# A change to a kernel

A Trainium2 kernel in raw Bass. Each change is traced through the code before it is run; then its result is given, and at the end why.

## The inputs

From the reference program:

~~~python
D_MODEL = 1024
BATCH = 1
SEQ = 512
DEPTH = 2
CTX_LEN = 256
GRID_W = 64
N_EVEN = (DEPTH + 1) // 2
N_ODD = DEPTH // 2
N_MOD = 9
D_FF = 2816
NORM_EPS = 1e-6
NEG_INF = -1e30
ROPE_BASE = 10000.0
NA_HEADS = 8
NA_HD = 64
NA_WIN_H = 8
NA_WIN_W = 16
NA_QB_W = 16
NA_KB_W = NA_QB_W + NA_WIN_W
NA_PROJ = 3 * NA_HEADS * NA_HD
DN_HEADS = 4
DN_DK = 128
DN_DV = 128
DN_CONV = 5
DN_CHUNK = 64
DN_QKV = DN_HEADS * (2 * DN_DK + DN_DV)
DN_PROJ = DN_QKV + DN_HEADS * DN_DV + 4 * DN_HEADS
EVEN_PROJ = NA_PROJ + DN_PROJ
EVEN_MIX_W = NA_HEADS * NA_HD + DN_HEADS * DN_DV
SWA_HEADS = 16
SWA_KV_HEADS = 4
SWA_HD = 64
SWA_WINDOW = 128
SWA_BLOCK = 128
ODD_PROJ = (SWA_HEADS + 2 * SWA_KV_HEADS) * SWA_HD
ODD_MIX_W = SWA_HEADS * SWA_HD
kernel_name = "hybrid_na_deltanet_swa_prefix_dit"
_drawn_inputs = setup_inputs
def setup_inputs(seed: int = 0) -> dict:
    key = jax.random.key(seed)
    ks = jax.random.split(key, 20)
    f32 = jnp.float32
    def nrm(k, shape, fan_in, gain=1.0):
        return jax.random.normal(k, shape, f32) * (gain * fan_in ** -0.5)
    dt = jnp.exp(jax.random.uniform(ks[14], (N_EVEN, 2, DN_HEADS), f32, math.log(1e-3), math.log(1e-1)))
    return {
        "x": jax.random.normal(ks[0], (BATCH, SEQ, D_MODEL), f32),
        "c": jax.random.normal(ks[1], (BATCH, D_MODEL), f32),
        "ctx": jax.random.normal(ks[2], (BATCH, CTX_LEN, D_MODEL), f32),
        "c_ctx": jax.random.normal(ks[3], (D_MODEL,), f32),
        "ada_w": nrm(ks[4], (DEPTH, D_MODEL, N_MOD * D_MODEL), D_MODEL, 0.5),
        "ada_b": 0.02 * jax.random.normal(ks[5], (DEPTH, N_MOD * D_MODEL), f32),
        "norm_g": 1.0 + 0.02 * jax.random.normal(ks[6], (DEPTH, 3, D_MODEL), f32),
        "ffn_w_up": nrm(ks[7], (DEPTH, 2, D_MODEL, 2 * D_FF), D_MODEL),
        "ffn_w_down": nrm(ks[8], (DEPTH, 2, D_FF, D_MODEL), D_FF),
        "even_w_in": nrm(ks[9], (N_EVEN, D_MODEL, EVEN_PROJ), D_MODEL),
        "even_w_out": nrm(ks[10], (N_EVEN, EVEN_MIX_W, D_MODEL), EVEN_MIX_W),
        "na_rpb": 0.1 * jax.random.normal(ks[11], (N_EVEN, NA_HEADS, 2 * NA_WIN_H - 1, 2 * NA_WIN_W - 1), f32),
        "dn_conv_w": nrm(ks[12], (N_EVEN, DN_CONV, DN_QKV), DN_CONV),
        "dn_a_log": jnp.log(jax.random.uniform(ks[13], (N_EVEN, 2, DN_HEADS), f32, 1.0, 16.0)),
        "dn_dt_bias": dt + jnp.log(-jnp.expm1(-dt)),
        "dn_norm_w": 1.0 + 0.02 * jax.random.normal(ks[15], (N_EVEN, DN_DV), f32),
        "odd_w_in": nrm(ks[16], (N_ODD, D_MODEL, ODD_PROJ), D_MODEL),
        "odd_w_out": nrm(ks[17], (N_ODD, ODD_MIX_W, D_MODEL), ODD_MIX_W),
        "swa_sink": jax.random.normal(ks[18], (N_ODD, SWA_HEADS), f32),
        "final_norm_g": 1.0 + 0.02 * jax.random.normal(ks[19], (D_MODEL,), f32),
    }
def setup_inputs(seed=0):
    import zlib
    import numpy as np
    out = dict(_drawn_inputs(seed))
    spreads = {}
    factors = {'norm_g': 7.243,
     'na_rpb': 23.609,
     'dn_norm_w': 8.0,
     'swa_sink': 8.0,
     'final_norm_g': 8.127}
    for name, (base, spread) in spreads.items():
        noise = np.random.default_rng([zlib.crc32(name.encode()), seed]).standard_normal(out[name].shape)
        drawn = base * np.exp(spread * noise) if base else spread * noise
        out[name] = __import__('jax').numpy.asarray(drawn.astype(out[name].dtype))
    for name, factor in factors.items():
        out[name] = (out[name] * factor).astype(out[name].dtype)
    return out
~~~

## The kernel

This version passes the check below. Parts that the changes do not touch are left out, as marked.

~~~python
import numpy as np
import concourse.bass as bass
from concourse import mybir
from contextlib import ExitStack
D = 1024
T_LAT, T_CTX = 512, 256
T = T_LAT + T_CTX
P = 128
KD = D // P
DEPTH = 2
N_MOD = 9
D_FF = 2816
# ... lines 13 to 17 left out
HD = 64
GRID_W, ROWS = 64, T_LAT // 64
# ... lines 20 to 22 left out
RAW_SLOTS, SPLIT_SLOTS = 4, 3
# ... lines 24 to 26 left out
RAW_LEAD = 2
FUSED = 3
NEG = -1e30
# ... lines 30 to 33 left out
TU = T + 2
# ... lines 35 to 61 left out
    over([i for i, x in enumerate(items) if x[0] in ("gate", "up", "down") and x[1:3] == (0, 1)][:-2],
         ada_chunks(1, range(N_MOD)))
    return plan
def schedule(mixers=True):
# ... lines 66 to 72 left out
    s += late(5, ffn_products(1, 1)) + [("norm", 6)]
    return s
# ... lines 75 to 80 stand in the diff
def attention_products(units):
    items = []
# ... lines 83 to 122 left out
    order = [("proj", 1, w, i) for w, n in (("k", 2), ("q", 8)) for i in range(n)]
# ... lines 124 to 143 left out
def build(nc, a, out, items):
# ... lines 145 to 147 left out
    slot_of = {x: n for n, (x, _, _) in enumerate(slots)}
    slot_at = np.concatenate([[0], np.cumsum([P * k * w for _, k, w in slots])]).tolist()
    number = {x: i for i, x in enumerate(items)}
# ... lines 151 to 156 left out
    glu_no = {x[1:]: i for i, x in enumerate([x for x in items if x[0] == "up"])}
    no = {kind: {x: i for i, x in enumerate([x for x in items if x[0] == kind])} for kind in {x[0] for x in items}}
# ... lines 159 to 162 left out
    proj_order = [x for x in items if x[0] == "proj" and x[1] == 0]
# ... lines 164 to 166 left out
    for x in items:
        if x[0] in RESIDUAL:
            residuals.append(x)
        elif x[0] == "norm" and residuals:
            for i, y in enumerate(residuals[-KD:]):
                squares[y] = (norm_no[x], i)
# ... lines 173 to 179 stand in the diff
    ahead = {m: [x for x in late_items if norm_of(x) == m and number[x] < number[("norm", m)]] for m in LATE_NORMS}
    put_off = {x for m in LATE_NORMS for x in ahead[m]}
    late_proj = {l: [x for x in late_items if x[0] == "proj" and x[1] == l] for l in range(DEPTH)}
    fused = ahead[0]
    with ExitStack() as ctx:
        def sb(name, shape, dt=f32):
            return ctx.enter_context(nc.sbuf_tensor(name, shape, dt))
        def sem(name):
            return ctx.enter_context(nc.semaphore(name))
        h = sb("h", [P, KD, T])
        raw = [sb(f"raw{i}", [P, KD * P]) for i in range(RAW_SLOTS)]
# ... lines 191 to 195 left out
        norm_g = sb("norm_g", [P, DEPTH * 3 + 1, KD])
        mod = sb("mod", [P, DEPTH, N_MOD, KD, 2])
# ... lines 198 to 204 left out
        sq = [sb(f"sq{i}", [P, TU]) for i in range(2)]
        c_cols, c_gate, scale_one = sb("c_cols", [P, KD, 2]), sb("c_gate", [P, KD, 2]), sb("scale_one", [P, KD])
        sumsq = sb("sumsq", [P, T])
        std = sb("std", [P, T])
        rstd = sb("rstd", [P, TU])
# ... lines 210 to 217 left out
        uh = ub("uh", [P, KD, TU], f32r)
        ul = ub("ul", [P, KD, TU], f32r)
# ... lines 220 to 224 left out
        ah = fb("ah", [P, KD, TU], f32r)
        al = fb("al", [P, KD, TU], f32r)
        sg = [fb(f"sg{i}", [P, TU]) for i in range(2)]
        af = [fb(f"af{i}", [P, TU]) for i in range(2)]
        ada_product = fb("ada_product", [P, D])
        guard.close()
# ... lines 231 to 237 stand in the diff
                                               for n in ("ab", "g", "beta", "gc", "eg", "nbe", "kdec", "egl"))
        sp_a, sp_e, ea = db("sp_a", [P, STEPS, 8]), db("sp_e", [P, STEPS, 8]), db("ea", [P, 8])
# ... lines 240 to 243 left out
        nv = vb("nv", [P, 4, T])
# ... lines 245 to 265 left out
        dE, dEM, dEQ, dA, dAT, dQS = ([wb(f"{n}{i}", [P, 4, P]) for i in range(4)] for n in ("dE", "dEM", "dEQ", "dA", "dAT", "dQS"))
        guard.close()
        dX, dY, dN, dQK = dEM, dE, dA, dEQ
# ... lines 269 to 275 left out
        m8 = ada_w[2][:, 0:6 * P].rearrange("p (b r c k) -> p b r c k", b=3, r=ROWS, c=4)
        bias_raw = [ada_w[i][:, 0:4 * P].rearrange("p (a r c k) -> p a r c k", a=2, r=ROWS, c=4) for i in range(2)]
        bias_out = [ada_w[i][:, 4 * P:8 * P] for i in range(2)]
        bias = [ada_w[i][:, :].rearrange("p (a k) -> p a k", a=2) for i in range(3)]
        wmask = [ada_w[i][:, 0:w] for i, w in enumerate((4 * P, 5 * P, 4 * P))]
# ... lines 281 to 286 left out
        x_loaded, c_loaded, const_loaded = [sem(f"x_loaded{i}") for i in range(KD)], sem("c_loaded"), sem("const_loaded")
        c_cols_loaded, terms_loaded = sem("c_cols_loaded"), sem("terms_loaded")
        scale_loaded = [sem(f"scale_loaded{i}") for i in range(KD)]
        c_cols_ready, scale_one_set, start_gain, start_shift = (sem(n) for n in
            "c_cols_ready scale_one_set start_gain start_shift".split())
        start_product_done = sem("start_product_done")
        raw_loaded = [sem(f"raw_loaded{i}") for i in range(RAW_SLOTS)]
        start_loaded = [sem(f"start_loaded{i}") for i in range(ADA_FIRST)]
        ada_loaded = [sem(f"ada_loaded{i}") for i in range(ADA_BUFS)]
        ada_summed = sem("ada_summed")
        ada_biased = sem("ada_biased")
        hi_split, lo_split = sem("hi_split"), sem("lo_split")
        product_done = sem("product_done")
# ... lines 300 to 306 stand in the diff
        ones_set, scaled, conv_biased, ab_biased = sem("ones_set"), sem("scaled"), sem("conv_biased"), sem("ab_biased")
        (conv_centre, conv_tap, convolved, staged, l2_squared, l2_std, l2_inv, l2_done, ab_read, gate_chain, gates_ready,
         cum_read, cum_scaled) = (sem(n) for n in
            "conv_centre conv_tap convolved staged l2_squared l2_std l2_inv l2_done ab_read gate_chain gates_ready cum_read cum_scaled".split())
        (dif_done, decay_ready, em_ready, eq_ready, lmat_done, a_ready, at_ready, qk_ready, x1_ready, y1_ready, n_ready, y_ready,
         x_ready, vb_ready, kd_ready, r_ready, qs_ready, vn_ready, s_ready, o_part, o_ready) = (sem("dn_" + n) for n in
            "dif_done decay_ready em_ready eq_ready lmat_done a_ready at_ready qk_ready x1_ready y1_ready n_ready y_ready x_ready vb_ready kd_ready r_ready qs_ready vn_ready s_ready o_part o_ready".split())
# ... lines 314 to 319 stand in the diff
        rpb_loaded, rpb_scaled, rpb_stored, bias_masked, bias_zeroed = (sem(n) for n in
            "rpb_loaded rpb_scaled rpb_stored bias_masked bias_zeroed".split())
        raw_bias_loaded = [sem(f"raw_bias_loaded{i}") for i in range(2)]
        bias_stored = [sem(f"bias_stored{i}") for i in range(2)]
        sink_scaled, sink_set, wmask_loaded = sem("sink_scaled"), sem("sink_set"), sem("wmask_loaded")
        (max_done, neg_max, exp_done, p0_normed, p1_normed, pt_act, pt_dve, inv_done, y_hi, y_lo, v_read, odd_read, rope_mul,
         rope_done) = (sem("at_" + n) for n in
            "max_done neg_max exp_done p0_normed p1_normed pt_act pt_dve inv_done y_hi y_lo v_read odd_read rope_mul rope_done".split())
        abs_done = sem("dn_abs_done")
        spilled_by = [sem(f"spilled_by{i}") for i in range(2)]
        out_ready, out_stored = sem("out_ready"), [sem(f"out_stored{i}") for i in range(2)]
        def work(x):
            return 2 * (x[1] % 2) + x[2]
        def group(x):
            return 2 * x[1] + x[2]
        def released(x):
# ... lines 336 to 352 left out
                return [(pt_dve, n)] + ([(pt_act, pt_act_no[x])] if x in pt_act_no else [])
# ... lines 354 to 361 stand in the diff
        for x in items:
            kind = x[0]
            if kind in ("dnA", "dnT"):
# ... lines 365 to 384 left out
        tenants, before = {}, {}
# ... lines 386 to 395 left out
        def banks_of(x):
            return psum[:, 512 * place[x][0]:512 * sum(place[x])]
        def start_bank(k):
            return banks_of(("start",))[:, 512 * (k % 2):512 * (k % 2) + 2]
        def segs_of(x):
            if x[0] in ("gate", "up", "down"):
                return segments(x[1], x[2])
            if x[0] == "norm":
                return [LAT] if x[1] >= 5 else [LAT, CTX]
            return [LAT] if x[:2] == ("out", 1) or x[:3] == ("proj", 1, "q") else [LAT, CTX]
# ... lines 406 to 421 left out
        def u_cols(lo, hi):
            off = U_LAT if hi <= T_LAT else U_CTX - T_LAT
            return slice(lo + off, hi + off)
# ... lines 425 to 469 left out
        def scores(x, a_):
            pair = banks_of(x)
# ... lines 472 to 504 left out
        def over_heads(m):
            return masks[:, m, :].unsqueeze(1).to_broadcast([P, 4, P])
# ... lines 507 to 509 left out
        o_part_no = {x: j for j, x in enumerate(
            [x for x in items if x[0] == "dnO" and not (SCAN[1 - x[2]].index(SCAN[x[2]][x[1]]) > x[1])])}
# ... lines 512 to 527 stand in the diff
        def l2_after(x):
            if not l2_items:
                return None
# ... lines 531 to 537 stand in the diff
        @block.sync
        def _(sp):
            weights_asked = [0]
            def load_raw(last):
                for n in range(weights_asked[0], min(last + 1, len(slots))):
                    _, k, w = slots[n]
                    if n >= RAW_SLOTS:
                        sp.wait_ge(lo_split, n - RAW_SLOTS + 1)
                    src = a["w"][slot_at[n]:slot_at[n + 1]].rearrange("(p c) -> p c", p=P)
                    sp.dma_start(raw[n % RAW_SLOTS][:, 0:k * w], src).then_inc(raw_loaded[n % RAW_SLOTS], 16)
                weights_asked[0] = max(weights_asked[0], last + 1)
# ... lines 549 to 559 left out
            sp.dma_start(rows[:, :], a["rows"].to_broadcast([P, 40])).then_inc(const_loaded, 16)
# ... lines 561 to 583 left out
            def load_nv(cols):
                sp.dma_start(nv[:, :, cols], scratch[12:16, :, cols].rearrange("k p t -> p k t")).then_inc(nv_loaded, 16)
            def load_nqk(cols):
                for w in range(2):
                    sp.dma_start(nqk[:, w, :, cols], scratch[4 + 4 * w:8 + 4 * w, :, cols].rearrange("k p t -> p k t")) \
                        .then_inc(nqk_loaded, 16)
            asked = [ADA_FIRST]
            def load_ada(last):
                upto = ADA_FIRST + sum(len(plan[i]) for i in plan if i <= last)
                for n in range(asked[0], upto):
                    sp.wait_ge(ada_summed, on_dve(max(ADA_FIRST, n - ADA_BUFS + 1)))
                    sp.dma_start(ada_w[n % ADA_BUFS][:, :], a["ada_w"][ada_order[n]]).then_inc(ada_loaded[n % ADA_BUFS], 16)
                asked[0] = max(asked[0], upto)
            for x in items:
                load_ada(number[x] if x[0] == "norm" and norm_no[x] else number[x] - ADA_LAG)
                if x in slot_of:
                    load_raw(slot_of[x] + (RAW_LEAD if x[0] == "proj" and x[1] == 0 else 0))
                if x[0] in ("gate", "up") and x[1:3] == (0, 0) and "dnA" in no:
                    if x[5] == 2 and x[0] == "gate":
                        sp.wait_ge(rpb_scaled, 1)
                        sp.dma_start(rpb8.rearrange("h r c -> (h r) c"), rpb_s[0:120, :]).then_inc(rpb_stored, 16)
                        sp.wait_ge(rpb_stored, 16)
                    if 2 <= x[5] < 10:
                        table(2 * x[5] - 4 + (x[0] == "up"))
# ... lines 608 to 611 left out
                            window(*wnd)
                        windows = windows[8:]
# ... lines 614 to 619 stand in the diff
                    for q in range(len(zt)):
                        load_z(q)
                if x == ("dnO", LAST - 1, 1):
                    sp.wait_ge(product_done, number[("dnK", LAST - 1, 1)] + 1)
# ... lines 624 to 626 left out
                if x == ("dnV", LAST, 1):
                    sp.wait_ge(product_done, number[x] + 1)
                    for cols in (slice(0, P), slice(3 * P, 4 * P)):
                        load_nv(cols)
                if x == ("dnK", LAST, 1):
                    sp.wait_ge(product_done, number[x] + 1)
# ... lines 633 to 669 left out
        def _(pool):
            nc.gpsimd.memset(eps[:, :], EPS).then_inc(eps_set, 1)
            nc.gpsimd.memset(rstd[:, 0:1], 1.0).then_inc(ones_set, 1)
            nc.gpsimd.memset(rstd[:, TU - 1:TU], 1.0).then_inc(ones_set, 1)
            done = [FUSED]
            def split_up_to(n_slots):
                while done[0] < min(n_slots, len(slots)):
# ... lines 677 to 680 left out
                    nc.gpsimd.tensor_tensor(wl[n % SPLIT_SLOTS][:, 0:k * w], raw[n % RAW_SLOTS][:, 0:k * w],
                                            wh[n % SPLIT_SLOTS][:, 0:k * w].bitcast(f32), ALU.subtract).then_inc(lo_split, 1)
                    done[0] += 1
            def norm_second(u):
                pool.wait_ge(inv_done, u + 1)
                nc.gpsimd.tensor_scalar(prob(u, 1), prob(u, 1), srec[:, u, 1:2], 1.0, ALU.mult, ALU.mult).then_inc(p1_normed, 1)
            for x in items:
                split_up_to(sum(number[y] <= number[x] + 2 for y, _, _ in slots))
                if x == ("norm", 0):
                    pool.wait_ge(rpb_loaded, 16)
                    nc.gpsimd.tensor_scalar(rpb_s[0:120, :], rpb_s[0:120, :], float(HD) ** 0.5, 1.0, ALU.mult, ALU.mult) \
                        .then_inc(rpb_scaled, 1)
                if x[0] == "dnA":
# ... lines 694 to 700 stand in the diff
                    d, n, b = x[2], group(x), work(x)
                    pool.wait_ge(a_ready, n + 1)
                    nc.gpsimd.tensor_tensor(dX[b][:, :, :], dA[b][:, :, :], over_heads(LEVEL[d]), ALU.mult).then_inc(x1_ready, 1)
                    pool.wait_ge(at_ready, n + 1)
                    pool.wait_ge(eq_ready, n + 1)
                    nc.gpsimd.tensor_tensor(dY[b][:, :, :], dAT[b][:, :, :], over_heads(LEVEL[1 - d]), ALU.mult).then_inc(y1_ready, 1)
# ... lines 707 to 741 left out
        def _(act):
# ... lines 743 to 901 left out
            for x in items:
                i = number[x]
                split_up_to(sum(number[y] <= i + 2 for y, _, _ in slots))
                if x[0] == "norm":
                    m = norm_no[x]
                    last = segs_of(x)[-1][1]
# ... lines 908 to 910 left out
                    nc.scalar.activation(std[:, 0:last], banks_of(x)[:, 0:last], ACT.Sqrt,
                                         bias=eps[:, :]).then_inc(std_ready, 1)
# ... lines 913 to 943 stand in the diff
                    if j:
                        act.wait_ge(l2_inv, j)
                    nc.scalar.activation(l2_root, banks_of(x)[:, 0:T], ACT.Sqrt, bias=eps[:, :]).then_inc(l2_std, 1)
# ... lines 947 to 958 left out
                    nc.scalar.activation(dE[b][:, :, :], dE[b][:, :, :], ACT.Exp, scale=-1.0).then_inc(decay_ready, 1)
# ... lines 960 to 968 stand in the diff
                    for hd in range(4):
                        ins = nc.scalar.activation(dQS[b][:, hd, :], pair4(banks_of(x), 1)[:, hd, :], ACT.Copy,
                                                   scale=eg[:, tile, 4 * d + hd:4 * d + hd + 1])
                    ins.then_inc(qs_ready, 1)
                elif x[0] == "dnU":
                    act.wait_ge(product_done, i + 1)
                    nc.scalar.activation(dVn[work(x)][:, :, :], pair4(banks_of(x), 0), ACT.Copy).then_inc(vn_ready, 1)
                elif x[0] == "vt":
                    act.wait_ge(product_done, i + 1)
                    if x[1] == 0:
# ... lines 979 to 982 left out
                        nc.scalar.activation(v_tile[:, tiles, :].rearrange("p c f -> p (c f)"), banks_of(x)[:, 0:w], ACT.Copy).then_inc(v_read, 1)
                    else:
                        nc.scalar.activation(sw_vt[:, 3 * x[2]:3 * x[2] + 3, :].rearrange("p c f -> p (c f)"),
                                             banks_of(x)[:, 0:6 * P], ACT.Copy).then_inc(v_read, 1)
# ... lines 987 to 999 left out
                elif x[0] == "PT":
                    u = x[1]
                    if x in pt_act_no:
# ... lines 1003 to 1005 left out
                        lo, hi = dve_tiles(u), 2 * width(u) // P
# ... lines 1007 to 1036 left out
        def _(dve):
# ... lines 1038 to 1085 left out
            def finish_product(x):
                scale_product(x)
                parts = pieces(x)
                if x[0] == "up":
# ... lines 1090 to 1092 left out
                    gate = [t for _, t, _ in pieces(("gate",) + x[1:])]
# ... lines 1094 to 1106 left out
            def conv_taps(c):
# ... lines 1108 to 1110 left out
                for n, j in enumerate((0, 1, 3, 4)):
# ... lines 1112 to 1114 left out
                    for (lo, hi), t, _ in pieces(proj_order[c]):
                        first, last = lo - min(sh, 0), hi - max(sh, 0)
# ... lines 1117 to 1160 left out
            def ada_chunk(c):
                layer, t, j = c
# ... lines 1163 to 1193 left out
            nc.vector.tensor_scalar(scale_one[:, :], ada_b[:, 0, 1, :], 1.0, None, ALU.add).then_inc(scale_one_set, 1)
# ... lines 1195 to 1202 left out
            for k in range(KD):
# ... lines 1204 to 1209 left out
                shift_low(0, k).then_inc(shift_lo, 1)
            add_square(0, KD - 1)
            dve.wait_ge(const_loaded, CONSTS)
            for x in items:
                i = number[x]
# ... lines 1215 to 1221 stand in the diff
                    ins.then_inc(rstd_ready, 1)
                    dve.wait_ge(rstd_ready, m + 1)
                    if x[1] in late_no:
# ... lines 1225 to 1270 stand in the diff
                                            rows[:, 8:24].unsqueeze(1).to_broadcast([P, STEPS, 16]), ALU.add).then_inc(ab_read, 1)
                elif x[0] == "l2":
                    j = no["l2"][x]
                    dve.wait_ge(l2_std, j + 1)
# ... lines 1275 to 1279 left out
                    nc.vector.scalar_tensor_tensor(out=qk, in0=l2_inverse, scalar=float(P) ** -0.5 if j < 4 else 1.0, in1=qk,
                                                   op0=ALU.mult, op1=ALU.mult).then_inc(l2_done, 1)
                elif x[0] == "cum":
# ... lines 1283 to 1286 left out
                    nc.vector.tensor_tensor(kdec[:, :, :], cols(48), gc[:, :, :], ALU.subtract).then_inc(cum_scaled, 1)
                    nc.vector.scalar_tensor_tensor(out=nbe[:, :, :], in0=beta[:, :, :], scalar=-1.0, in1=eg[:, :, :],
                                                   op0=ALU.mult, op1=ALU.mult).then_inc(cum_read, 1)
                elif x[0] == "dnA":
                    d, n, tile, b = x[2], group(x), SCAN[x[2]][x[1]], work(x)
                    dve.wait_ge(product_done, i + 1)
                    nc.vector.tensor_tensor(dE[b][:, :, :], pair4(banks_of(x), 0), per_head(gc, tile, d),
                                            ALU.subtract).then_inc(dif_done, 1)
# ... lines 1295 to 1297 left out
                elif x[0] == "dnT":
                    d, n, b = x[2], group(x), work(x)
                    dve.wait_ge(product_done, i + 1)
                    dve.wait_ge(eq_ready, n + 1)
                    nc.vector.tensor_tensor(dQK[b][:, :, :], pair4(banks_of(x), 1), dEQ[b][:, :, :], ALU.mult).then_inc(qk_ready, 1)
# ... lines 1303 to 1312 stand in the diff
                    nc.vector.tensor_tensor(dVb[b][:, :, :], pair4(banks_of(x), 0), per_head(beta, tile, d), ALU.mult).then_inc(vb_ready, 1)
                    if x[1] < LAST:
                        dve.wait_ge(cum_scaled, 3)
                        nc.vector.tensor_tensor(dKd[b][:, :, :], pair4(banks_of(x), 1), per_head(kdec, tile, d),
                                                ALU.mult).then_inc(kd_ready, 1)
# ... lines 1318 to 1327 left out
                elif x[0] == "dnO":
                    d, st, tile, n, b = x[2], x[1], SCAN[x[2]][x[1]], group(x), work(x)
                    oa = o_acc[:, tile, :].rearrange("p (h e) -> p h e", e=P)
                    pair = banks_of(x)
# ... lines 1332 to 1399 left out
                elif x[0] == "O" and last_of_group(x[1]):
# ... lines 1401 to 1403 left out
                    dst, src, hi = y_target(low, u), y_source(group_bank(x), u), y_target(high, u)
# ... lines 1405 to 1440 left out
        def _(pe):
            def dense_step(x, k, xh, xl):
                n, pair = slot_of[x], banks_of(x)
# ... lines 1444 to 1470 left out
            for x in items:
                i = number[x]
                pair = banks_of(x)
# ... lines 1474 to 1503 left out
                    t_ab = out_tile(("proj", 0, "ab", 0))
# ... lines 1505 to 1507 left out
                elif x in slot_of:
                    m = u_source(x)
# ... lines 1510 to 1520 stand in the diff
                    if x[0] == "out" and x[2] == 0:
# ... lines 1522 to 1524 left out
                    dense(x, *src, ready=ready).then_inc(product_done, 1)
                elif x[0] == "l2":
                    j = no["l2"][x]
                    pe.wait_ge(l2_squared, j + 1)
                    for lo, hi in (LAT, CTX):
                        ins = nc.tensor.matmul(pair[:, lo:hi], ones_w[:, :], l2_sq[j % 2][:, lo:hi], start=True, stop=True)
# ... lines 1531 to 1537 stand in the diff
                                         start=True, stop=True)
                    nc.tensor.matmul(pair[:, 48:96], ones_w[:, :], decay[:, :, :].rearrange("p t c -> p (t c)"),
# ... lines 1540 to 1562 left out
                elif x[0] == "dnN":
                    d, k, n, b = x[2], x[3], group(x), work(x)
                    if k == 1:
                        pe.wait_ge(at_ready, n + 1)
# ... lines 1567 to 1582 stand in the diff
                    pe.wait_ge(y_ready, no["dnY"][("dnY",) + x[1:]] + 1)
                    for hd in range(4):
                        ins = nc.tensor.transpose(pair4(pair, 0)[:, hd, :], dY[b][:, hd, :], ident[:, :])
# ... lines 1586 to 1648 left out
                elif x[0] == "S":
# ... lines 1650 to 1654 left out
                    heads = [attention(u, a_) for a_ in range(2)]
# ... lines 1656 to 1692 left out
    per = SWA_HEADS // SWA_KV
    return [(2 * (t // per) + a) * per + t % per for a in range(2)]
def mixer_weight(x, inputs):
# ... lines 1696 to 1710 left out
    return np.concatenate([w[HD * q:HD * q + HD, cols] for t in range(KD) for q in query_heads(t)], 0)
def constants():
# ... lines 1713 to 1719 stand in the diff
        qc = 16 * jb + np.arange(16)
        kc = min(max(16 * jb - 8, 0), 32) + np.arange(32)
        start = np.clip(qc - 8, 0, 48)[:, None]
        ok = (kc >= start) & (kc < start + 16)
        m8.append(np.tile(np.where(ok, 0.0, NEG * HD ** 0.5), (ROWS, ROWS)))
    open_, left, right = np.zeros((P, P)), np.where(j >= i, 0.0, NEG * HD ** 0.5), np.where(j <= i, 0.0, NEG * HD ** 0.5)
    wmask = [np.concatenate([open_, open_] + side, 1) for side in ([open_, right], [left, open_, right], [left, open_])]
    t = np.arange(T_LAT)
    inv = np.power(np.float32(10000.0), -np.arange(0, 32, 2, dtype=np.float32) / np.float32(32))
    feat = np.arange(P) % HD
    pos = np.where((feat < 32)[:, None], t // GRID_W, t % GRID_W).astype(np.float32)
# ... lines 1731 to 1737 stand in the diff
    }
def layouts(inputs, items):
    x = np.concatenate([inputs["x"][0], inputs["ctx"][0]], 0).T
# ... lines 1741 to 1772 left out
~~~

## The check

Each version is built for the chip and then run in the instruction-level simulator with its race detector on. The run must end, and the outputs must be finite and agree with the reference within bounds. A version can fail by a data race, a semaphore race, a deadlock, NaN or inf, wrong values, a read of memory that it has not written, or a refusal by the build. The simulator fills memory that was never written with NaN and refuses most reads of bytes that still belong to an earlier tile.

## Change 1, to the kernel above

~~~diff
--- before.py
+++ after.py
@@ -75,6 +75,7 @@
 SCAN = [[4, 5, 0, 1, 2, 3], [5, 4, 3, 2, 1, 0]]
 STEPS = T // P
 LEVELS = 7
+HALF = P // 2
 LAST = STEPS - 1
 DNY = [4, 5, 1, 2, 0, 3]
 DNY_EARLY = 4
@@ -173,7 +174,6 @@
     norm_items = [x for x in items if x[0] == "norm"]
     final = norm_items[-1]
     late_no = {m: i for i, m in enumerate(LATE_NORMS)}
-    early_no = {x[1]: i for i, x in enumerate([x for x in norm_items if x[1] not in late_no])}
     norm_of = lambda x: 3 * x[1] + 2 * x[2] if x[0] in ("gate", "up", "down") else 3 * x[1] + 1
     late_items = [x for x in items if x[0] in ("gate", "up", "proj") and norm_of(x) in late_no]
     scaled_no = {x: i for i, x in enumerate(late_items)}
@@ -231,7 +231,8 @@
         guard, db = region("deltanet")
         dqkv = db("dqkv", [P, 3, DN_HEADS, T])
         o_acc = db("o_acc", [P, STEPS, 4 * P])
-        masks = db("masks", [P, 4 + 2 * LEVELS, P])
+        masks = db("masks", [P, 8, P])
+        couple = db("couple", [P, LEVELS - 2, HALF])
         cacc = [db(f"cacc{i}", [P, T]) for i in range(2)]
         n_small = STEPS * 8
         ab, decay, beta, gc, eg, nbe, kdec, egl = (db(n, [P, STEPS, 16 if n == "ab" else 8])
@@ -300,7 +301,6 @@
         sc_ready, eps_set = sem("sc_ready"), sem("eps_set")
         mod_ready = sem("mod_ready")
         squared, sq_summed, std_ready, rstd_ready = sem("squared"), sem("sq_summed"), sem("std_ready"), sem("rstd_ready")
-        normed, u_hi, u_lo = sem("normed"), sem("u_hi"), [sem(f"u_lo{i}") for i in range(2)]
         silu_done, glu_done, a_hi, a_lo = sem("silu_done"), sem("glu_done"), sem("a_hi"), sem("a_lo")
         h_updated = sem("h_updated")
         late_hi, late_lo, shift_hi, shift_lo = sem("late_hi"), sem("late_lo"), sem("shift_hi"), sem("shift_lo")
@@ -314,6 +314,7 @@
         (o_summed, o_std, o_inv, o_normed, dny_read, dny_hi, dny_lo) = (sem("dn_" + n) for n in
             "o_summed o_std o_inv o_normed y_read y_hi y_lo".split())
         z_loaded = [sem(f"z_loaded{j}") for j in range(len(zt))]
+        at2_ready, rotate_loaded = sem("at2_ready"), sem("rotate_loaded")
         masks_loaded, table_made, bias_made, nv_loaded, nqk_loaded, m8_loaded, rope_loaded = (sem(n) for n in
             "masks_loaded table_made bias_made nv_loaded nqk_loaded m8_loaded rope_loaded".split())
         bias_loaded = [sem(f"bias_loaded{i}") for i in range(3)]
@@ -354,8 +355,8 @@
             if kind == "cum":
                 return [(cum_read, 2)]
             if kind == "dnT":
-                return [(at_ready, n), (qk_ready, n)]
-            return [({"norm": std_ready, "gate": silu_done, "up": glu_done, "l2": l2_std,
+                return [(at2_ready, n), (qk_ready, n)]
+            return [({"norm": std_ready, "l2": l2_std,
                       "cum": cum_read, "dnA": lmat_done, "dnN": n_ready, "dnY": y_ready, "dnX": x_ready, "dnV": kd_ready,
                       "dnU": vn_ready, "dnO": o_ready, "dny": dny_read, "vt": v_read, "rope": rope_done, "abt": ab_read}[kind], n)]
         place, turn = {}, 0
@@ -512,16 +513,6 @@
         y_tile = lambda t: o_acc[:, t, :].rearrange("p (k q) -> p k q", q=P)
         u_tile = lambda t: slice(P * t, P * t + P)
         dny_split_at = {("S", j): j for j in range(STEPS)}
-        def normed_tile(k):
-            return sq[0] if k % 2 == 0 else (sq[1], std)[k // 2 % 2]
-        def low_part(engine, wait_ge, x, k):
-            m, layer, s = early_no[x[1]], x[1] // 3, x[1] % 3
-            wait_ge(u_hi, KD * m + k + 1)
-            for v, (lo, hi) in enumerate(segs_of(x)):
-                ins = engine.scalar_tensor_tensor(out=ul[:, k, lo:hi], in0=normed_tile(k)[:, lo:hi],
-                                                  scalar=mod[:, layer, 3 * s, k, v:v + 1],
-                                                  in1=uh[:, k, lo:hi].bitcast(f32), op0=ALU.add, op1=ALU.subtract)
-            ins.then_inc(u_lo[k % 2], 1)
         def mod_terms(x, *terms):
             layer, s = x[1] // 3, x[1] % 3
             return max(term_no[layer, 3 * s + t] for t in terms) + 1
@@ -531,7 +522,24 @@
             at = number[x]
             ahead = [j for j, y in enumerate(l2_items) if number[y] == at + 4]
             return ahead[0] if ahead else None
-        U, STRICT, LEVEL = [0, 1], [2, 3], [4, 4 + LEVELS]
+        U, STRICT, LEVEL = [0, 1], [2, 3], [4, 6]
+        below, above = slice(0, HALF), slice(HALF, P)
+        odd_part, even_part = [above, below], [below, above]
+        def heads(t):
+            return t.rearrange("p (h s) -> p h s", s=P)
+        flat = [t[:, :] for t in raw]
+        dAT2, dAT4 = ([heads(flat[d][:, 4 * P * i:4 * P * i + 4 * P]) for d in range(2)] for i in range(2))
+        dNI = [heads(flat[2][:, 4 * P * d:4 * P * d + 4 * P]) for d in range(2)]
+        def rotated(t, k):
+            return t.rearrange("p h (l g) -> p h g l", l=2 ** (k + 1))
+        def a_odd(x, hd):
+            d, k = x[2], x[3]
+            if k == LEVELS - 1:
+                return dAT[work(x)][:, hd, odd_part[d]]
+            t = dAT2[d] if k < 4 else dAT4[d]
+            return t[:, hd, odd_part[d]] if k % 2 == 0 else t[:, hd, :].rearrange("p (r b) -> p r b", b=2)[:, :, 1 - d]
+        def quarter(x):
+            return banks_of(x)[:, 0:4 * HALF].rearrange("p (h s) -> p h s", s=HALF)
         def pair4(pair, half):
             return pair[:, 512 * half:512 * half + 512].rearrange("p (h s) -> p h s", s=P)
         block = ctx.enter_context(nc.Block())
@@ -614,6 +622,11 @@
                 if x == ("proj", 0, "dq", 0):
                     sp.wait_ge(h_updated, KD * len(PARTS))
                     sp.dma_start(masks[:, :, :], a["masks"]).then_inc(masks_loaded, 16)
+                    sp.dma_start(couple[:, :, :], a["couple"]).then_inc(masks_loaded, 16)
+                if x == ("dnA", 0, 0):
+                    sp.wait_ge(product_done, number[("proj", 0, "nv", 3)] + 1)
+                    for d in range(2):
+                        sp.dma_start(dNI[d], a["rotate"]).then_inc(rotate_loaded, 16)
                 if x == ("dnV", 0, 0):
                     for half in range(2):
                         sp.wait_ge(spilled_by[half], 16 * 8)
@@ -694,7 +707,7 @@
                     d, n, b = x[2], group(x), work(x)
                     pool.wait_ge(decay_ready, n + 1)
                     if n == 0:
-                        pool.wait_ge(masks_loaded, 16)
+                        pool.wait_ge(masks_loaded, 32)
                     nc.gpsimd.tensor_tensor(dEM[b][:, :, :], dE[b][:, :, :], over_heads(STRICT[d]), ALU.mult).then_inc(em_ready, 1)
                     nc.gpsimd.tensor_tensor(dEQ[b][:, :, :], dE[b][:, :, :], over_heads(U[d]), ALU.mult).then_inc(eq_ready, 1)
                 elif x[0] == "dnT":
@@ -913,31 +926,11 @@
                     if x[1] in late_no:
                         for y in ahead[x[1]]:
                             finish_product(y)
-                    elif x != final:
-                        layer, s = x[1] // 3, x[1] % 3
-                        for k in range(KD):
-                            act.wait_ge(normed, KD * early_no[x[1]] + k + 1)
-                            for v, (lo, hi) in enumerate(segs_of(x)):
-                                ins = nc.scalar.activation(uh[:, k, lo:hi], normed_tile(k)[:, lo:hi], ACT.Identity,
-                                                           bias=mod[:, layer, 3 * s, k, v:v + 1])
-                            ins.then_inc(u_hi, 1)
                 elif x in scaled_no:
                     if x not in put_off:
                         finish_product(x)
                     if x == ("proj", 0, "nv", 0):
                         gates()
-                elif x[0] == "gate":
-                    g = glu_no[x[1:]]
-                    last = segs_of(x)[-1][1]
-                    act.wait_ge(product_done, i + 1)
-                    if g >= 2:
-                        act.wait_ge(glu_done, g - 1)
-                    nc.scalar.activation(sg[g % 2][:, 0:last], banks_of(x)[:, 0:last], ACT.Silu).then_inc(silu_done, 1)
-                elif x[0] == "up":
-                    g, c = glu_no[x[1:]], x[4]
-                    last = segs_of(x)[-1][1]
-                    act.wait_ge(glu_done, g + 1)
-                    nc.scalar.activation(ah[:, c, 0:last], af[g % 2][:, 0:last], ACT.Copy).then_inc(a_hi, 1)
                 elif x[0] == "l2":
                     j = no["l2"][x]
                     act.wait_ge(product_done, i + 1)
@@ -960,9 +953,17 @@
                 elif x[0] == "dnT":
                     act.wait_ge(product_done, i + 1)
                     nc.scalar.activation(dAT[work(x)][:, :, :], pair4(banks_of(x), 0), ACT.Copy).then_inc(at_ready, 1)
+                    for k, t in ((2, dAT2[x[2]]), (4, dAT4[x[2]])):
+                        ins = nc.scalar.activation(rotated(t, k), pair4(banks_of(x), 0).rearrange("p h (g l) -> p h g l", l=2 ** (k + 1)),
+                                                   ACT.Copy)
+                    ins.then_inc(at2_ready, 1)
                 elif x[0] == "dnY":
+                    d, k, b = x[2], x[3], work(x)
                     act.wait_ge(product_done, i + 1)
-                    nc.scalar.activation(dY[work(x)][:, :, :], pair4(banks_of(x), 0), ACT.Copy).then_inc(y_ready, 1)
+                    if k < LEVELS - 1:
+                        nc.scalar.activation(dY[b][:, :, :], pair4(banks_of(x), 0), ACT.Copy).then_inc(y_ready, 1)
+                    else:
+                        nc.scalar.activation(dY[b][even_part[d], :, odd_part[d]], quarter(x)[even_part[d]], ACT.Copy).then_inc(y_ready, 1)
                 elif x[0] == "dnK":
                     d, tile, b = x[2], SCAN[x[2]][x[1]], work(x)
                     act.wait_ge(product_done, i + 1)
@@ -1215,7 +1216,6 @@
                 if x[0] == "norm":
                     m = norm_no[x]
                     last = segs_of(x)[-1][1]
-                    layer, s = x[1] // 3, x[1] % 3
                     dve.wait_ge(std_ready, m + 1)
                     for lo, hi in segs_of(x):
                         ins = nc.vector.reciprocal(rstd[:, u_cols(lo, hi)], std[:, lo:hi])
@@ -1225,46 +1225,17 @@
                         dve.wait_ge(ones_set, 2)
                         for y in ahead[x[1]]:
                             finish_product(y)
-                    elif x != final:
-                        dve.wait_ge(mod_ready, mod_terms(x, 0, 1))
-                    for k in range(0 if x[1] in late_no else KD):
-                        if x == final:
-                            if k >= 2:
-                                dve.wait_ge(out_stored[k % 2], 16 * (k // 2))
-                            nc.vector.scalar_tensor_tensor(out=sq[k % 2][:, 0:last], in0=h[:, k, 0:last],
-                                                           scalar=norm_g[:, 3 * DEPTH, k:k + 1], in1=rstd[:, u_cols(0, last)],
-                                                           op0=ALU.mult, op1=ALU.mult).then_inc(out_ready, 1)
-                            continue
-                        if k >= 2 and k % 2 == 0:
-                            dve.wait_ge(u_lo[0], KD // 2 * early_no[x[1]] + k // 2)
-                        elif k >= 4:
-                            dve.wait_ge(u_lo[1], KD // 2 * early_no[x[1]] + k // 2 - 1)
-                        for v, (lo, hi) in enumerate(segs_of(x)):
-                            ins = nc.vector.scalar_tensor_tensor(out=normed_tile(k)[:, lo:hi], in0=h[:, k, lo:hi],
-                                                                 scalar=mod[:, layer, 3 * s + 1, k, v:v + 1],
-                                                                 in1=rstd[:, u_cols(lo, hi)], op0=ALU.mult, op1=ALU.mult)
-                        ins.then_inc(normed, 1)
-                        if k:
-                            low_part(nc.vector, dve.wait_ge, x, k - 1)
-                    if x != final and x[1] not in late_no:
-                        low_part(nc.vector, dve.wait_ge, x, KD - 1)
+                    for k in range(KD if x == final else 0):
+                        if k >= 2:
+                            dve.wait_ge(out_stored[k % 2], 16 * (k // 2))
+                        nc.vector.scalar_tensor_tensor(out=sq[k % 2][:, 0:last], in0=h[:, k, 0:last],
+                                                       scalar=norm_g[:, 3 * DEPTH, k:k + 1], in1=rstd[:, u_cols(0, last)],
+                                                       op0=ALU.mult, op1=ALU.mult).then_inc(out_ready, 1)
                 elif x in scaled_no:
                     if x not in put_off:
                         finish_product(x)
                     if x == ("proj", 0, "nv", 1):
                         gates()
-                elif x[0] == "up":
-                    g, c = glu_no[x[1:]], x[4]
-                    last = segs_of(x)[-1][1]
-                    dve.wait_ge(product_done, i + 1)
-                    dve.wait_ge(silu_done, g + 1)
-                    if g >= 2:
-                        dve.wait_ge(a_lo, g - 1)
-                    nc.vector.tensor_tensor(af[g % 2][:, 0:last], sg[g % 2][:, 0:last], banks_of(x)[:, 0:last],
-                                            ALU.mult).then_inc(glu_done, 1)
-                    dve.wait_ge(a_hi, g + 1)
-                    nc.vector.tensor_tensor(al[:, c, 0:last], af[g % 2][:, 0:last], ah[:, c, 0:last].bitcast(f32),
-                                            ALU.subtract).then_inc(a_lo, 1)
                 elif x[0] == "abt":
                     dve.wait_ge(product_done, i + 1)
                     nc.vector.tensor_tensor(ab[:, :, :], banks_of(x)[:, 0:96].rearrange("p (t c) -> p t c", c=16),
@@ -1303,10 +1274,23 @@
                 elif x[0] == "dnN":
                     d, k, b = x[2], x[3], work(x)
                     dve.wait_ge(product_done, i + 1)
-                    nc.vector.tensor_tensor(dN[b][:, :, :], pair4(banks_of(x), 0), over_heads(LEVEL[d] + k), ALU.mult).then_inc(n_ready, 1)
+                    o, e = odd_part[d], even_part[d]
+                    if k == 1:
+                        nc.vector.tensor_tensor(rotated(dN[b][:, :, :], 2), pair4(banks_of(x), 0).rearrange("p h (g l) -> p h g l", l=8),
+                                                over_heads(LEVEL[d] + 1).rearrange("p h (g l) -> p h g l", l=8), ALU.mult).then_inc(n_ready, 1)
+                    elif k < LEVELS - 1:
+                        if k == 2 and x[1] == 0:
+                            dve.wait_ge(rotate_loaded, 32)
+                        nc.vector.tensor_tensor(dNI[d][o].rearrange("p h (b x r) -> p h b x r", b=2, x=2)[:, :, :, d],
+                                                quarter(x)[o].rearrange("p h (r b) -> p h b r", b=2),
+                                                couple[o, k - 2, :].rearrange("p (b r) -> p b r", b=2).unsqueeze(1)
+                                                .to_broadcast([HALF, 4, 2, HALF // 2]), ALU.mult).then_inc(n_ready, 1)
+                    else:
+                        nc.vector.tensor_scalar(dN[b][o, :, e], quarter(x)[o], -1.0, None, ALU.mult).then_inc(n_ready, 1)
                 elif x[0] == "dnX":
                     dve.wait_ge(product_done, i + 1)
-                    nc.vector.tensor_copy(dX[work(x)][:, :, :], pair4(banks_of(x), 0)).then_inc(x_ready, 1)
+                    e = even_part[x[2]]
+                    nc.vector.tensor_copy(dX[work(x)][:, :, e], pair4(banks_of(x), 0)[:, :, e]).then_inc(x_ready, 1)
                 elif x[0] == "dnV":
                     d, tile, b = x[2], SCAN[x[2]][x[1]], work(x)
                     dve.wait_ge(product_done, i + 1)
@@ -1510,11 +1494,8 @@
                     ready = None
                     if x[0] in ("gate", "up", "proj") and fresh_norm[0] != m:
                         fresh_norm[0] = m
-                        if m in late_no:
-                            pe.wait_ge(shift_lo, KD + late_no[m])
-                            ready = lambda k: pe.wait_ge(late_lo, KD * late_no[m] + k + 1)
-                        else:
-                            ready = lambda k: pe.wait_ge(u_lo[k % 2], KD // 2 * early_no[m] + k // 2 + 1)
+                        pe.wait_ge(shift_lo, KD + late_no[m])
+                        ready = lambda k: pe.wait_ge(late_lo, KD * late_no[m] + k + 1)
                     if x[0] == "down" and x[4] == 0:
                         first = glu_no[next(y for y in items if y[0] == "up" and y[1:4] == x[1:4])[1:]]
                         ready = lambda k: pe.wait_ge(a_lo, first + k + 1)
@@ -1531,7 +1512,7 @@
                     ins.then_inc(product_done, 1)
                 elif x[0] == "cum":
                     pe.wait_ge(gates_ready, 1)
-                    pe.wait_ge(masks_loaded, 16)
+                    pe.wait_ge(masks_loaded, 32)
                     cols = lambda b: pair[:, b:b + 48].rearrange("p (t c) -> p t c", c=8)
                     for d in range(2):
                         nc.tensor.matmul(cols(0)[:, :, 4 * d:4 * d + 4], masks[:, U[d], :], decay[:, :, 4 * d:4 * d + 4],
@@ -1567,16 +1548,29 @@
                         pe.wait_ge(x1_ready, n + 1)
                     else:
                         pe.wait_ge(x_ready, no["dnX"][("dnX", x[1], d, k - 1)] + 1)
+                    if k == 2:
+                        pe.wait_ge(at2_ready, n + 1)
                     for hd in range(4):
-                        ins = nc.tensor.matmul(pair4(pair, 0)[:, hd, :], dAT[b][:, hd, :], dX[b][:, hd, :], start=True, stop=True)
+                        if k == 1:
+                            ins = nc.tensor.matmul(pair4(pair, 0)[:, hd, :], dAT[b][:, hd, :], dX[b][:, hd, :], start=True, stop=True)
+                        else:
+                            ins = nc.tensor.matmul(quarter(x)[odd_part[d], hd, :], a_odd(x, hd), dX[b][:, hd, even_part[d]],
+                                                   start=True, stop=True)
                     ins.then_inc(product_done, 1)
                 elif x[0] == "dnY":
                     d, k, n, b = x[2], x[3], group(x), work(x)
                     pe.wait_ge(n_ready, no["dnN"][("dnN",) + x[1:]] + 1)
                     if k == 1:
                         pe.wait_ge(y1_ready, n + 1)
+                    if k == 2 and x[1] == 0:
+                        pe.wait_ge(rotate_loaded, 32)
+                    o, e = odd_part[d], even_part[d]
                     for hd in range(4):
-                        ins = nc.tensor.matmul(pair4(pair, 0)[:, hd, :], dN[b][:, hd, :], dY[b][:, hd, :], start=True, stop=True)
+                        if k == LEVELS - 1:
+                            ins = nc.tensor.matmul(quarter(x)[e, hd, :], dN[b][o, hd, e], dY[b][o, hd, o], start=True, stop=True)
+                        else:
+                            ins = nc.tensor.matmul(pair4(pair, 0)[:, hd, :], (dN[b] if k == 1 else dNI[d])[:, hd, :], dY[b][:, hd, :],
+                                                   start=True, stop=True)
                     ins.then_inc(product_done, 1)
                 elif x[0] == "dnX":
                     b = work(x)
@@ -1713,7 +1707,11 @@
     i, j = np.arange(P)[:, None], np.arange(P)[None, :]
     f = lambda x: np.asarray(x, np.float32)
     level = lambda b: f(i == j) - f((i // b == j // b + 1) & ((j // b) % 2 == 0))
-    lower = [level(2 ** k) for k in range(LEVELS)]
+    lower = [level(2 ** k) for k in range(2)]
+    q, r = np.arange(P)[:, None] % HALF, np.arange(HALF)[None, :]
+    couple = [-f(q % 2 ** (LEVELS - 1 - k) == r % 2 ** (LEVELS - 1 - k)) for k in range(2, LEVELS)]
+    couple = [c.reshape(P, HALF // 2, 2).transpose(0, 2, 1).reshape(P, HALF) for c in couple]
+    rotate = f((i % 2) * HALF + i // 2 == j)
     masks = [f(i <= j), f(i >= j), f(i > j), f(i < j)] + lower + [m.T for m in lower]
     m8 = []
     for jb in (0, 1, 3):
@@ -1731,7 +1729,7 @@
     ang = pos * inv[feat % 16][:, None]
     sign = np.where(feat % 32 < 16, -1.0, 1.0)[:, None]
     return {
-        "masks": f(np.stack(masks, 1)), "m8": f(np.concatenate(m8, 1)), **{f"wmask{n}": f(m) for n, m in enumerate(wmask)},
+        "masks": f(np.stack(masks, 1)), "couple": f(np.stack(couple, 1)), "rotate": f(np.tile(rotate[:, None, :], (1, 4, 1))), "m8": f(np.concatenate(m8, 1)), **{f"wmask{n}": f(m) for n, m in enumerate(wmask)},
         "rope_c": f(np.cos(ang)), "rope_s": f(np.sin(ang) * sign), "rope_p": f(j == (i ^ 16)),
         "ident": np.eye(P, dtype=np.float32), "ones_w": np.ones((P, P), np.float32),
         "mean_w": np.full((P, P), 1.0 / D, np.float32),
~~~

### Trace

1. Diff in order.
- `HALF = 64`; `early_no` goes.
- `masks` goes from 18 to 8 planes; new `couple` is [P,5,64].
- Semaphores `normed`, `u_hi`, `u_lo` go; `at2_ready`, `rotate_loaded` come.
- The `dnT` bank is released on `at2_ready`; `gate`/`up` leave the release table.
- `normed_tile`, `low_part` go. Helpers lay `dAT2`, `dAT4`, `dNI` over `raw[0]`, `raw[1]`, `raw[2]`.
- SP loads `couple` and two `rotate` tiles; `masks_loaded` waits become 32.
- ACT, DVE and PE lose the early-norm and gate/up branches.
- ACT `dnT` adds rotated copies; `dnY`, `dnN`, `dnX` use half blocks from k = 2 or 6.
- Constants `couple`, `rotate` are added.

2. Do the removed branches lose a wait? The DVE, ACT and PE parts of `normed`, `u_hi`, `u_lo` all go together. Gate, up and proj items fall to `elif x in scaled_no`, provided every such norm is in `LATE_NORMS`, whose value is left out. PE now indexes `late_no[m]` directly, so a missing norm would be a build error; no printed line shows one.

3. Is the rotated arithmetic right? At k=1, `rotated(dN, 2)` sends index g*8+l to l*16+g, so the bit order (top first) becomes 2,1,0,6,5,4,3. `rotate` sends i to (i%2)*64 + i//2, moving the lowest bit to the top. The k=2 product uses top bit 2 and its rotation puts bit 3 on top; after k=5 the order is 6,5,4,3,2,1,0, natural for k=6. The rows are right.

4. Do the A columns match? k=2 takes `dAT2[:, hd, odd_part]`, top bit 2. k=3 takes the lowest bit `b = 1-d`, which is bit 3, in order r; the target position is b*64+r. k=4 and k=5 do the same on `dAT4`, laid out with l=32 and bit 4 on top. k=6 uses plain `dAT`. The contraction stays over natural partitions, since `dX` has natural partitions and permuted columns. These match.

5. Where do the coupling columns go? For d=0, even column 2r+b with top bit 0 rotates to b*64 + 0*32 + r. The output view `(b x r)` indexed with x=d gives that; for d=1 the top bit 1 gives x=1. `couple` is reordered to (b r) on the host as well. Odd rows never hold a rotation one in those columns, so overwriting them leaves the ones intact, and k=2..5 overwrite the same places. Values close.

6. Are half-partition operands legal? `quarter(x)[odd_part]` starts at partition 64 or 0; four heads by 64 columns is 256 fp32, inside one 2 KiB bank. At k=6 lhsT and rhs share start partition 64 for d=0 and the output starts at 0. All four matmuls of an item use one row tile. The DVE output has dims [64,4,2,32]. Nothing here fails.

7. Is every byte read at k=6 written? `dN[b][o, :, e]` is written just before. `dY[e, :, o]` gets the missing block; the two diagonal blocks stay. `dX` receives only columns `e`, and `dnN` for k>1 reads only `even_part` columns. Closed by those slices.

8. `masks_loaded` receives two DMAs of 16 and both printed waits ask for 32, the full sum, so neither partial completion passes. `rotate_loaded` gets 2*16 = 32, waited on by DVE and PE at the first k=2 of either direction.

9. `dAT2[d]` is single per direction while `dAT` has four buffers. Could `dnT` of step s+1 overwrite it while `dnN` of step s still reads? ACT waits for `product_done` of the new `dnT`, so only item order decides, and the lines that set it are left out. This stays open.

10. Who else owns `raw`? `load_raw` fills `raw[n % RAW_SLOTS]`, four slots of 1024 columns. `dAT2[d]`, `dAT4[d]` fill all 1024 columns of `raw[0]` and `raw[1]`, and `dNI` fills all of `raw[2]`. The call is `load_raw(slot_of[x] + (RAW_LEAD if x[0] == "proj" and x[1] == 0 else 0))` with `RAW_LEAD = 2`. At the last layer-0 projection, slot n, SP therefore asks for n+1 and n+2 as well. The only wait is `lo_split` >= n+2-4+1 = n-1, which the projections themselves satisfy.

11. Which slots are n+1 and n+2? Weights of later dense items, naturally the first `("out", 0, ...)` products: PE's `x in slot_of` branch covers `out`. Pool splits only while `number[y] <= number[x] + 2`, so these weights stay in `raw` until two items before their product, with the deltanet items between. n+1 and n+2 occupy two of four slots; the new tiles take three. At least one collides whatever n%4 is: for n%4=0 they are `raw[1]`, `raw[2]`; for n%4=1, `raw[2]`, `raw[3]`; for n%4=2, `raw[3]`, `raw[0]`; for n%4=3, `raw[0]`, `raw[1]`.

12. Does a wait order the new writers with that load? The ACT copies into `rotated(t, k)` follow `act.wait_ge(product_done, i + 1)` for `dnT` alone; no `raw_loaded` wait is added. The `rotate` DMA waits for `product_done` of `("proj", 0, "nv", 3)`, which shows that projection's raw was consumed, not that the prefetches landed or were split. The Trainium skill's DMA page says two DMAs are not ordered by queue or engine, only by the completion semaphore. The prefetch write and the new tile's write touch the same bytes unordered.

13. Could a cap stop the prefetch? `load_raw` is printed whole and clips only at `len(slots)`, with layer 1 still to come. The definition of `slots` is left out, but `dense_step` indexes it by item. Later, Pool would also subtract from raw bytes that ACT or DVE overwrote, so the out weights would be wrong too.

14. Weighing: the half-block algebra, masks and counts hold. The fault met first is the unordered write over the prefetched raw slot, on every schedule in which out weights follow the projections; step 9 is only possible. Wrong values would come behind it. The forecast is a data race on `raw`, with some doubt left by the omitted slot list.

Verdict before the run: it fails with a data race (chance of passing: 33 in 100).

### Result

The version failed with a data race.

~~~text
RaceCondition: Single-core race (core 0)
WRITE(raw2) without proper synchronization with prior op WRITE(raw2) that updates raw_loaded2 to 400, but this WRITE only waited on raw_loaded2 >= 384. Both are SDMA packets (numbered per (queue, engine) ring, over the whole run, in the order their producers registered them): prior is packets on HWDGE queue of SP (qSPDynamicHW) engines 0,1,2,3,4,5,6,7,8,9,10,11,12,13,14,15 (#424 on engine 0); current is packets on HWDGE queue of SP (qSPDynamicHW) engines 0,1,2,3,4,5,6,7,8,9,10,11,12,13,14,15 (#425 on engine 0): same ring (engine 0), but no packet from #424 up to (not including) #425 carries DM [cut]
Prior Instruction I-648 :  SP DMACopy wait:S[lo_split]>=95 out=[dt.float32@raw2_set:[[1024, 128], [1, 1024]]] in=[dt.float32@in_w_set+12468224:[[1024, 128], [1, 1024]]] queue=qSPDynamicHW mode=Copy oob_is_err=True cce_op=AluOpType.bypass single_packet=False ant_dge_precooked=True  update:S[raw_loaded2]+=16
Current Instruction I-650 :  SP DMACopy wait:S[product_done]>=110 out=[dt.float32@raw2_set:[[1024, 128], [1, 512]]] in=[dt.float32@in_rotate_set:[[512, 128], [1, 512]]] queue=qSPDynamicHW mode=Copy oob_is_err=True cce_op=AluOpType.bypass single_packet=False ant_dge_precooked=True  update:S[rotate_loaded]+=16
~~~

## Trying a fix

Steps 10 to 12 found this: I-648 loads slot 98 into `raw2` (95 = 98 - 4 + 1; `raw_loaded2` reaches 400); I-650, the `rotate` DMA, overwrites it, waiting only for `product_done` 110. The repair must stop prefetch at the projections and delay later weights past the last `dnY`.

~~~diff
--- before.py
+++ after.py
@@ -547,4 +547,5 @@
         def _(sp):
             weights_asked = [0]
+            proj_end = max((slot_of[y] for y in proj_order), default=-1)
             def load_raw(last):
                 for n in range(weights_asked[0], min(last + 1, len(slots))):
@@ -552,4 +553,6 @@
                     if n >= RAW_SLOTS:
                         sp.wait_ge(lo_split, n - RAW_SLOTS + 1)
+                    if "dnY" in no and n == proj_end + 1:
+                        sp.wait_ge(product_done, max(number[y] for y in items if y[0] == "dnY") + 1)
                     src = a["w"][slot_at[n]:slot_at[n + 1]].rearrange("(p c) -> p c", p=P)
                     sp.dma_start(raw[n % RAW_SLOTS][:, 0:k * w], src).then_inc(raw_loaded[n % RAW_SLOTS], 16)
@@ -606,5 +609,5 @@
                 load_ada(number[x] if x[0] == "norm" and norm_no[x] else number[x] - ADA_LAG)
                 if x in slot_of:
-                    load_raw(slot_of[x] + (RAW_LEAD if x[0] == "proj" and x[1] == 0 else 0))
+                    load_raw(min(slot_of[x] + RAW_LEAD, proj_end) if x[0] == "proj" and x[1] == 0 else slot_of[x])
                 if x[0] in ("gate", "up") and x[1:3] == (0, 0) and "dnA" in no:
                     if x[5] == 2 and x[0] == "gate":
~~~

No out weight enters `raw` before the deltanet tiles, and the first later load waits for the last `dnY`, after which PE reads none of them. Slot and semaphore counts stay. Two risks rest on left-out lines: SP may wait on ACT or Pool just before the first out item, and step 9's single `dAT2` per direction may be overwritten early. Both seem less likely than a pass. Chance of passing: 72 in 100.

The patched version passed the check.

The run confirms that the cap and the `dnY` wait together end the race; the patched version was not run on a chip. This is a cure: the cap and the `dnY` wait keep later weights out of the reused buffers until their last reader is done. It gives up the two-slot prefetch past the projections. "No out weight" in the forecast guesses at the left-out slot list.

## Why change 1 failed

The skill's DMA page decides the case: the same queue does not order two writes; what the page tells the author to wait on is the first one's completion semaphore. A wait on that semaphore alone would end the message but let `dNI` destroy weights still to be used, so the patch holds the load itself back.

A chip would be harmed: landing order could corrupt `dNI`, and weights still needed would be overwritten. Neither effect was run. In the printed lines of the kernel before the change, nothing but weights uses `raw`.

The trace in hindsight. Steps 10 to 12 decided it. Step 1 is false in "`dnX` use half blocks from k = 2 or 6": the new `dnX` copy takes only columns `e` at every k. Nothing rested on it. Step 11's claim that the prefetched slots belong to later products rested on the left-out slot list; the pass under a cap at the last projection fits it. Step 2 rested on the unseen `LATE_NORMS`; the build got through. Step 9's single `dAT2[d]` depends on left-out item order; the failing run did not settle it, and the patched version passed with it unchanged.

To carry over. When new tiles are laid over a ring of load buffers, run the loader's lead past the last item before the reuse and list which slots it has already requested. Each such load into a reused buffer must either be held back until the new tile's last use or be finished and consumed before the new writer.
